# A change to a kernel

A Trainium2 kernel in Tile. Each change is traced through the code before it is run; then its result is given, and at the end why.

## The inputs

From the reference program:

~~~python
D_MODEL = 1024
BATCH = 1
SEQ = 512
DEPTH = 1
DEC_BATCH = 1
DEC_SEQ = 2048
PAST_LEN = 128
GRID_W = 64
D_MIX = D_MODEL
HEAD_DIM = 64
NA_HEADS = 4
NA_ROWS = 8
NA_COLS = 16
NA_WIDTH = NA_HEADS * HEAD_DIM
FN_GROUPS = 4
FN_GROUP_DIM = 64
FN_WIDTH = FN_GROUPS * FN_GROUP_DIM
MLA_HEADS = 4
MLA_Q_LORA = 256
MLA_KV_LORA = 128
MLA_NOPE = 64
MLA_ROPE = 32
MLA_V = 64
MLA_WIDTH = MLA_HEADS * MLA_V
MLA_Q_BLOCK = 128
ROPE_THETA = 10000.0
SGU_HEADS = 4
SGU_HEAD_DIM = 64
SGU_WIDTH = SGU_HEADS * SGU_HEAD_DIM
SGU_CHUNK = 128
D_IN = 3 * NA_WIDTH + FN_WIDTH + MLA_Q_LORA + MLA_KV_LORA + MLA_ROPE + 2 * SGU_WIDTH
D_FF = 2816
CONV_WIDTH = 3
ALPHA = (2 * DEPTH) ** 0.25
BETA = (8 * DEPTH) ** -0.25
LN_EPS = 1e-5
RMS_EPS = 1e-6
kernel_name = 'hymba_natten_fnet_mla_gmlp_encoder'
_drawn_inputs = setup_inputs
def setup_inputs(seed: int = 0) -> dict:
    key = jax.random.key(seed)
    ks = jax.random.split(key, 23)
    def nrm(k, shape, scale):
        return jax.random.normal(k, shape, jnp.float32) * scale
    L = DEPTH
    return {
        'x_prompt': nrm(ks[0], (BATCH, SEQ, D_MODEL), 1.0),
        'x_sample': nrm(ks[1], (DEC_BATCH, DEC_SEQ, D_MODEL), 1.0),
        'emb_ln_g': 1.0 + nrm(ks[2], (D_MODEL,), 0.05),
        'emb_ln_b': nrm(ks[3], (D_MODEL,), 0.02),
        'w_in': nrm(ks[4], (L, D_MODEL, D_IN), D_MODEL ** -0.5),
        'na_rpb': nrm(ks[5], (L, NA_HEADS, 2 * NA_ROWS - 1, 2 * NA_COLS - 1), 0.1),
        'mla_q_g': 1.0 + nrm(ks[6], (L, MLA_Q_LORA), 0.05),
        'w_uq': nrm(ks[7], (L, MLA_Q_LORA, MLA_HEADS, MLA_NOPE + MLA_ROPE), MLA_Q_LORA ** -0.5),
        'mla_kv_g': 1.0 + nrm(ks[8], (L, MLA_KV_LORA), 0.05),
        'w_ukv': nrm(ks[9], (L, MLA_KV_LORA, MLA_HEADS, MLA_NOPE + MLA_V), MLA_KV_LORA ** -0.5),
        'sgu_ln_g': 1.0 + nrm(ks[10], (L, SGU_WIDTH), 0.05),
        'sgu_ln_b': nrm(ks[11], (L, SGU_WIDTH), 0.02),
        'sgu_w': nrm(ks[12], (L, SGU_HEADS, SGU_CHUNK, SGU_CHUNK), SGU_CHUNK ** -0.5),
        'sgu_b': 1.0 + nrm(ks[13], (L, SGU_HEADS, SGU_CHUNK), 0.05),
        'w_out': nrm(ks[14], (L, D_MIX, D_MODEL), BETA * D_MIX ** -0.5),
        'ln1_g': 1.0 + nrm(ks[15], (L, D_MODEL), 0.05),
        'ln1_b': nrm(ks[16], (L, D_MODEL), 0.02),
        'w_up': nrm(ks[17], (L, D_MODEL, 2 * D_FF), D_MODEL ** -0.5),
        'conv_w': nrm(ks[18], (L, CONV_WIDTH, 2 * D_FF), 0.5),
        'conv_b': nrm(ks[19], (L, 2 * D_FF), 0.02),
        'w_down': nrm(ks[20], (L, D_FF, D_MODEL), BETA * D_FF ** -0.5),
        'ln2_g': 1.0 + nrm(ks[21], (L, D_MODEL), 0.05),
        'ln2_b': nrm(ks[22], (L, D_MODEL), 0.02),
    }
def setup_inputs(seed=0):
    import zlib
    import numpy as np
    out = dict(_drawn_inputs(seed))
    spreads = {}
    factors = {'emb_ln_b': 2.767,
     'na_rpb': 34.79,
     'mla_q_g': 8.0,
     'mla_kv_g': 8.0,
     'sgu_ln_g': 25.965,
     'sgu_ln_b': 45.545,
     'sgu_b': 18.979,
     'ln1_b': 2.792,
     'conv_b': 7.609,
     'ln2_b': 2.835}
    for name, (base, spread) in spreads.items():
        noise = np.random.default_rng([zlib.crc32(name.encode()), seed]).standard_normal(out[name].shape)
        drawn = base * np.exp(spread * noise) if base else spread * noise
        out[name] = __import__('jax').numpy.asarray(drawn.astype(out[name].dtype))
    for name, factor in factors.items():
        out[name] = (out[name] * factor).astype(out[name].dtype)
    return out
~~~

## The kernel

This version passes the check below. Parts that the changes do not touch are left out, as marked.

~~~python
import math
import numpy as np
import concourse.bass as bass
import concourse.tile as tile
from concourse import mybir
from concourse.masks import make_identity
F32 = mybir.dt.float32
F32R = mybir.dt.float32r
AF = mybir.ActivationFunctionType
ALU = mybir.AluOpType
AX = mybir.AxisListType
P = 128
D = 1024
KD = D // P
SEQS = ((0, 512), (1, 2048))
D_IN = 1952
D_FF = 2816
NF = D_FF // P
GRID_W = 64
ALPHA = 2.0 ** 0.25
LN_EPS = 1e-5
RMS_EPS = 1e-6
BIG = 1e30
RO = 5
RSZ = 800
NA_TYPES = {"A": (0, 384, 0), "B": (384, 512, -4), "C": (896, 384, -4), "P": (1280, 256, 0)}
NA_COLS = 1536
CW = (0, 8, 24, 32)
FF_BLOCKS = (((1, 0, 896),), ((1, 896, 896),), ((1, 1792, 256), (0, 0, 512)))
TOK0 = (2048, 0)
KEPT = (1, 2, 3, 5, 6)
XW = 900
HW = 450
def shape_constants():
# ... lines 35 to 39 left out
    c["rope_c"] = np.tile(np.concatenate([cos.T, cos.T], axis=0), (4, 1))
    c["rope_s"] = np.tile(np.concatenate([-sin.T, sin.T], axis=0), (4, 1))
    def cs(a, b, n):
        k = (a * b) % n
        th = 2.0 * np.pi * k.astype(np.float64) / n
        return np.cos(th), np.sin(th)
    i64, i128 = np.arange(64), np.arange(128)
    C, S = cs(i64[:, None], i64[None, :], 64)
# ... lines 48 to 52 left out
    C, S = cs(i128[:, None], i128[None, :], 128)
    c["dft1"] = np.concatenate([C, -S, S, C], axis=1)
    for s, T in SEQS:
        B = T // P
        CB = P // B
        p = np.arange(P)
        C, S = cs((p % B)[:, None], i128[None, :], T)
        c[f"tw{s}"] = np.concatenate([C, C, S, -S], axis=1)
        C, S = cs(np.arange(B)[:, None], np.arange(B)[None, :], B)
# ... lines 62 to 71 left out
        off, n, _ = NA_TYPES[t]
# ... lines 73 to 83 left out
def bcast(ap, n):
    return bass.AP(ap.tensor, ap.offset, [list(ap.ap[0]), [0, n]] + [list(x) for x in ap.ap[1:]])
def rows(ap, n=P):
    return bass.AP(ap.tensor, ap.offset, [[0, n]] + [list(x) for x in ap.ap])
class Builder:
    def __init__(self, tc, I, outs):
        self.tc, self.nc, self.I, self.outs = tc, tc.nc, I, outs
        self.uid = 0
    def t(self, pool, shape, tag, dt=F32, bufs=None):
        self.uid += 1
        kw = {} if bufs is None else {"bufs": bufs}
        return pool.tile(shape, dt, tag=tag, name=f"{tag}_{self.uid}", **kw)
    def load(self, out, in_):
        self.nc.sync.dma_start(out, in_)
    def store(self, out, in_):
        self.nc.sync.dma_start(out, in_)
    def hi(self, out, src, eng):
        nc = self.nc
        if eng == "act":
            nc.scalar.copy(out, src)
        elif eng == "dve":
            nc.vector.tensor_copy(out, src)
        else:
            nc.gpsimd.tensor_scalar(out, src, 1.0, 0.0, op0=ALU.mult, op1=ALU.add)
    def split(self, src, hi, lo, hi_eng="pool", lo_eng="pool"):
        nc = self.nc
        self.hi(hi, src, hi_eng)
        e = nc.gpsimd if lo_eng == "pool" else nc.vector
        e.tensor_tensor(lo, src, hi.bitcast(F32), op=ALU.subtract)
    def evac(self, ps, hi, lo):
        self.split(ps, hi, lo, "act", "dve")
    def mm3(self, ps, wh, wl, xh, xl, first, last):
        mm = self.nc.tensor.matmul
        mm(ps, wh, xh, start=first, stop=False)
        mm(ps, wh, xl, start=False, stop=False)
        mm(ps, wl, xh, start=False, stop=last)
    def rstd(self, small, out, var, eps, scale, tag):
        nc = self.nc
        s = self.t(small, list(out.shape), tag + "s")
        nc.scalar.activation(s, var, AF.Sqrt, bias=eps, scale=scale)
        nc.vector.reciprocal(out, s)
    def moments(self, small, x, tag):
        nc = self.nc
        st = self.t(small, [P, 2, 6], tag + "st")
        for i in range(2):
            nc.vector.bn_stats(st[:, i], x[:, i * 512:(i + 1) * 512])
        mv = self.t(small, [P, 2], tag + "mv")
        nc.vector.bn_aggr(mv, st)
        r = self.t(small, [P, 1], tag + "r")
        self.rstd(small, r, mv[:, 1:2], self.eps_ln, 1.0, tag)
        return mv[:, 0:1], r
    def normalize(self, small, x, tag):
        mu, r = self.moments(small, x, tag)
        self.nc.vector.tensor_scalar(x, x, mu, r, op0=ALU.subtract, op1=ALU.mult)
    def affine(self, x, g, b, eng="pool"):
        e = self.nc.gpsimd if eng == "pool" else self.nc.vector
        e.tensor_tensor(x, x, g, op=ALU.mult)
        e.tensor_tensor(x, x, b, op=ALU.add)
    def build(self):
        tc, nc, I = self.tc, self.nc, self.I
        with tc.tile_pool(name="cst", bufs=1, reuse_waits="tile") as cst, tc.tile_pool(name="scr", bufs=1, space=bass.MemoryType.DRAM) as scr:
# ... lines 145 to 150 left out
            def const(v, tag):
                a = self.t(cst, [P, 1], tag)
                nc.vector.memset(a, v)
                return a
# ... lines 155 to 178 left out
            with tc.tile_pool(name="arena", bufs=1, reuse_waits="tile") as self.A:
                self.phase1()
                psum = tc.tile_pool(name="p2p", bufs=1, space=bass.MemoryType.PSUM, reuse_waits="tile")
                self.pp = pp = psum.__enter__()
                mps = tc.tile_pool(name="mps", bufs=2, side="right", reuse_waits="tile")
                s1 = mps.__enter__()
                with tc.tile_pool(name="ffw", bufs=1, reuse_waits="tile") as w2, \
                        tc.tile_pool(name="ffs", bufs=2, reuse_waits="tile") as s2:
# ... lines 187 to 190 left out
                with tc.tile_pool(name="mls", bufs=2, reuse_waits="tile") as ms:
# ... lines 192 to 194 left out
                    wr = tc.tile_pool(name="wring", bufs=1, side="right", reuse_waits="tile")
                    self.wr = wr.__enter__()
                    self.wr2cm = tc.tile_pool(name="wring2", bufs=1, side="right", reuse_waits="tile")
# ... lines 198 to 208 left out
    def a(self, i, shape, dt=F32):
        return self.t(self.A, shape, f"a{i}", dt)
    def phase1(self):
        tc, nc, I = self.tc, self.nc, self.I
        w_in = I["w_in"][0].rearrange("(k p) n -> p k n", p=P)
        with tc.tile_pool(name="p1w", bufs=1, reuse_waits="tile") as wp, tc.tile_pool(name="p1x", bufs=1, reuse_waits="tile") as xp, \
                tc.tile_pool(name="p1s", bufs=2, reuse_waits="tile") as sp, \
                tc.tile_pool(name="p1p", bufs=1, space=bass.MemoryType.PSUM, reuse_waits="tile") as pp:
# ... lines 217 to 222 left out
            def load_w(i):
                f, c0, n = min(i, 13), max(i - 13, 0) * P, 32 if i == 15 else P
                s0 = src_off[i]
                raw = self.t(xp, [P, KD, P], "uv", bufs=2)
                self.load(raw[:, :, :n], w_in[:, :, s0:s0 + n])
                self.split(raw[:, :, :n], wh[f][:, :, c0:c0 + n], wl[f][:, :, c0:c0 + n], "act", "dve" if i > 4 and i % 2 else "pool")
# ... lines 229 to 232 left out
            def sgu_consts():
                self.load(sg, rows(I["sgu_ln_g"][0]))
                self.load(sb, rows(I["sgu_ln_b"][0]))
                for h in range(4):
                    self.load(bsb[64 * (h % 2):64 * (h % 2) + 64, h // 2], rows(I["sgu_b"][0, h], 64))
                wraw = self.t(xp, [P, 4, P], "uv", bufs=2)
                self.load(wraw, I["sgu_w"][0].rearrange("h p q -> p h q"))
                ps = self.t(pp, [P, 4, P], "tr", bufs=2)
                for h in range(4):
                    nc.tensor.transpose(ps[:, h], wraw[:, h], self.ident)
                nc.scalar.copy(wsT, ps)
            def bias_table():
                rt = self.t(xp, [4, RSZ // 32, 32], "uv", bufs=2)
                nc.vector.memset(rt, 0.0)
                self.load(rt[:, RO:RO + 15, 0:31], I["na_rpb"][0])
                nc.vector.tensor_scalar(rt, rt, -1.0, None, op0=ALU.mult)
                self.store(self.R, rt.rearrange("h a b -> h (a b)"))
            def conv_consts():
                raw = self.t(xp, [2 * NF, 4, P], "uv", bufs=2)
                for i in range(3):
                    self.load(raw[:, i], I["conv_w"][0, i].rearrange("(f p) -> f p", p=P))
                self.load(raw[:, 3], I["conv_b"][0].rearrange("(f p) -> f p", p=P))
                ps = self.t(pp, [P, 4, 2 * NF], "tr", bufs=2)
                for i in range(4):
                    nc.tensor.transpose(ps[:, i], raw[:, i], self.ident[:2 * NF, :2 * NF])
                nc.scalar.copy(self.cc, ps)
# ... lines 259 to 302 left out
            def turn(b):
                xh, xl = [], []
                for k in range(KD):
                    ps = self.t(pp, [P, 512], "tr", bufs=2)
                    for t in range(4):
                        nc.tensor.transpose(ps[:, t * P:(t + 1) * P], xs[b][t][:, k * P:(k + 1) * P], self.ident)
                    xh.append(self.t(xp, [P, 512], "xTh", F32R, bufs=9))
                    xl.append(self.t(xp, [P, 512], "xTl", F32R, bufs=9))
                    self.evac(ps, xh[k], xl[k])
                xT[b] = xh, xl
# ... lines 313 to 403 left out
        tc, nc, I, pp = self.tc, self.nc, self.I, self.pp
# ... lines 405 to 407 left out
        def scaled(raw, g, hi, lo):
            nc.gpsimd.tensor_scalar(hi, raw, g, 0.0, op0=ALU.mult, op1=ALU.add)
            nc.vector.scalar_tensor_tensor(lo, raw, g, hi.bitcast(F32), op0=ALU.mult, op1=ALU.subtract)
        uq = I["w_uq"][0].rearrange("(k p) h e -> p k h e", p=P)
        wraw = self.a(11, [P, 3, 512])
# ... lines 413 to 466 left out
                def qproj(m):
                    ps = self.t(pp, [P, 512], "s", bufs=3)
                    for k in range(2):
                        sl = slice(m * P, (m + 1) * P)
                        self.mm3(ps, uqh[:, k, sl], uql[:, k, sl], ch[:, k], cl[:, k], k == 0, k == 1)
                    return ps
# ... lines 473 to 522 left out
    def natten(self, nxt, before, small):
        with self.tc.tile_pool(name="naw", bufs=1, reuse_waits="tile") as wp, self.tc.tile_pool(name="nas", bufs=2, reuse_waits="tile") as sp:
            yield from self.natten_body(wp, sp, nxt, before, small)
    def natten_body(self, wp, sp, ahead, before, small):
        nc, I, pp = self.nc, self.I, self.pp
# ... lines 528 to 531 left out
        CFG = [dict(T=512, nr=8, types="P", ch0=(0,), lo=1280, n=256, ilo=(0, 0), nrep=(1, 1)),
# ... lines 533 to 536 left out
        def raw(s, j, i):
            if s == 0:
                if i == 0:
                    st["raw", j] = self.a((9, 6)[j], [P, 3, 512])
                a = st["raw", j][:, i]
                self.load(a, self.z[s][2 * i + j])
                return a
            a = self.a((3, 4)[cnt["raw"] % 2], [P, CFG[s]["T"]])
            cnt["raw"] += 1
            self.load(a, self.z[s][2 * i + j])
            return a
# ... lines 548 to 591 left out
        def table(s, j, c, hh):
            C = CFG[s]
# ... lines 594 to 610 left out
        def scores(u):
            s, j, c, hh, i = u
            C = CFG[s]
# ... lines 614 to 622 left out
            E = self.t(sp, [P, 512], "E", bufs=5)
# ... lines 624 to 632 left out
        def flip(u):
            s, j, c, hh, i = u
            C = CFG[s]
# ... lines 636 to 642 left out
            E = st.pop(("E", u))
# ... lines 644 to 650 left out
        def values(s, j, c, hh):
            C = CFG[s]
# ... lines 653 to 677 left out
        def turnover():
            st["cm"].__exit__(None, None, None)
            before.__exit__(None, None, None)
            st["cm"] = self.tc.tile_pool(name="nab", bufs=2, reuse_waits="tile")
            st["pool"] = st["cm"].__enter__()
            st["big"] = True
        st["cm"] = self.tc.tile_pool(name="nap", bufs=2, reuse_waits="tile")
        st["pool"], st["big"] = st["cm"].__enter__(), False
        LAG = 3
# ... lines 687 to 724 left out
    def fourier(self, wp, sp):
        tc, nc, I, pp = self.tc, self.nc, self.I, self.pp
        def table(name, n):
            raw = self.t(sp, [P, n], "A", bufs=2)
            self.load(raw, I[name])
            hi = self.t(wp, [P, n], "h_" + name, F32R)
            lo = self.t(wp, [P, n], "l_" + name, F32R)
            self.split(raw, hi, lo)
            return hi, lo
# ... lines 734 to 736 left out
        for s, T in SEQS:
            B = T // P
            CB = P // B
            tw = self.t(wp, [P, 512], "tw", bufs=2)
            self.load(tw, I[f"tw{s}"])
            for j in range(2):
# ... lines 743 to 763 left out
                for q4 in range(2 * nct // 4):
                    Yh = self.t(sp, [P, 4, 2, P], "Yh", F32R)
                    Yl = self.t(sp, [P, 4, 2, P], "Yl", F32R)
                    for q2 in range(2):
# ... lines 768 to 776 left out
                        A = self.t(sp, [P, 2, 2, P], "A", bufs=2)
# ... lines 778 to 797 left out
    def mla(self, sp):
        nc, pp = self.nc, self.pp
        QG = 256
        units = [(s, h, g, q) for s, T in SEQS[::-1] for h in range(4) for g in range(T // QG) for q in range(2)]
        K, V, Q, E, PT, PO = {}, {}, {}, {}, {}, {}
# ... lines 803 to 806 left out
        def slot(s, name, shape, dt):
            r = rings[s][name]
            i = r[cnt[name] % len(r)]
            cnt[name] += 1
            return self.a(i, shape, dt)
        def load_k(s, h, c):
            csl = slice(c * 512, c * 512 + 512)
            raw = self.t(sp, [P, 512], "raw", bufs=3)
            self.load(raw[0:64], self.K[s][h // 2, 64 * (h % 2):64 * (h % 2) + 64, csl])
            self.load(raw[64:96], self.Kr[s][:, csl])
            if c % 2 == 0:
                K[s, h] = K.get((s, h), []) + [slot(s, "K", [96, 2, min(2, nk(s)), 512], F32R)]
            k = K[s, h][c // 2][:, :, c % 2]
            self.split(raw[0:96], k[:, 0], k[:, 1], "act", "dve" if h == 0 else "pool")
            K[s, h, c] = k
        def load_v(s, h):
# ... lines 823 to 829 left out
            for c in range(n):
                raw = self.t(sp, [P, 4, 64], "raw", bufs=3)
                self.load(raw, self.V[s][c * 512:c * 512 + 512, 64 * h:64 * h + 64].rearrange("(t p) e -> p t e", p=P))
                t4 = slice(4 * c, 4 * c + 4)
                self.split(raw, v[:, t4, 0], v[:, t4, 1], "act", "pool")
            V[s, h] = v
        def load_q(s, h, g):
            gsl = slice(g * QG, g * QG + QG)
            raw = self.t(sp, [P, QG], "raw", bufs=3)
            self.load(raw[0:64], self.Q[s][h // 2, 64 * (h % 2):64 * (h % 2) + 64, gsl])
            self.load(raw[64:96], self.Q[s][2, 32 * h:32 * h + 32, gsl])
            q = self.t(sp, [96, 2, QG], "Q", F32R, bufs=3)
            self.split(raw[0:96], q[:, 0], q[:, 1])
            Q[s, h, g] = q
        def scores(u, c):
# ... lines 845 to 857 left out
        def softmax(u):
# ... lines 859 to 861 left out
            if nk(s) > 1:
                m = self.t(sp, [P, 1], "mm", bufs=6)
                nc.vector.tensor_reduce(m, E[u][1], axis=AX.X, op=ALU.max)
            nm = self.t(sp, [P, 1], "mnm", bufs=6)
# ... lines 866 to 871 left out
        def turn(u, c):
# ... lines 873 to 879 left out
            for k in range(4):
                kk = c * 4 + k
                nc.tensor.transpose(pt[:, k], e[:, kk * P:(kk + 1) * P], self.ident)
            if c == 0 and nk(s) > 1 and q == 0:
                pf = self.t(sp, [P, 4, P], "pf", bufs=1)
                nc.scalar.copy(pf, pt)
                self.split(pf, ph, pl)
            else:
                self.evac(pt, ph, pl)
        def values(grp, c):
            s, h, g = grp
            n = nk(s)
            if c == 0:
                PO[grp] = self.t(pp, [P, QG], "o", bufs=2)
            ph, pl = PT.pop((s, h, g, c))
            for k in range(4):
                v = V[s, h][:, 4 * c + k].rearrange("p a d -> p (a d)")
                nc.tensor.matmul(PO[grp], v, ph[:, k], start=c == 0 and k == 0, stop=False)
                nc.tensor.matmul(PO[grp], v, pl[:, k], start=False, stop=c == n - 1 and k == 3)
        def finish(grp):
            s, h, g = grp
            po = PO.pop(grp)
            hb = self.t(sp, [64, QG], "mhb", bufs=1)
            nc.scalar.copy(hb, po[64:128])
            o = self.t(sp, [64, QG], "om", bufs=1)
            nc.vector.tensor_tensor(o, po[0:64], hb, op=ALU.add)
            self.store(self.mix[s][512 + 64 * h:512 + 64 * h + 64, g * QG:g * QG + QG], o)
        lag = (5, 2)
        N = len(units)
        turns, outs = {}, {}
        for i, u in enumerate(units):
            y = i + lag[u[0]]
            turns.setdefault(y, []).append(u)
            if u[3] == 1:
                outs.setdefault(y + 1, []).append(u[:3])
        seen = set()
        def once(f, *a):
            if (f, a) not in seen:
                seen.add((f, a))
                f(*a)
# ... lines 920 to 924 left out
        for x in range(max(outs) + 1):
# ... lines 926 to 928 left out
            if a:
# ... lines 930 to 937 left out
                if (g, q) == (0, 1):
                    once(load_v, s, h)
                    n = (s, h + 1) if h < 3 else (s - 1, 0)
                    if n[0] >= 0:
                        for c in range(min(2, nk(n[0]))):
                            once(load_k, *n, c)
                if s == 1 and h == 2 and (g, q) == (0, 0):
                    self.load_wout()
            for c in range(4):
                if a and c < nk(a[0]):
                    scores(a, c)
                if b and c < nk(b[0]):
                    turn(b, c)
                if p and c < nk(p[0]):
                    values(p, c)
            if a:
# ... lines 954 to 957 left out
    def wtile(self):
        return self.t(self.wr, [P, KD, P], "w", F32R, bufs=12)
    def wraw(self, src):
        raw = self.t(self.wr, [P, KD, P], "wraw", bufs=2)
        self.load(raw, src)
        return raw
    def load_wout(self):
        H = D // 2
        self.W = {}
        wo = self.I["w_out"][0].rearrange("(k p) (a n) -> p k a n", p=P, a=KD)
        flat = lambda a: a.rearrange("p k n -> p (k n)")
        rest = self.halves((10, 12))
        for k in range(KD):
            raw = flat(self.wraw(wo[:, k]))
            for h in range(2):
                u = flat(self.wtile()) if k < 6 else next(rest)
                self.split(raw[:, h * H:(h + 1) * H], u[:, :H], u[:, H:], "act", "pool")
                self.W[k, h] = u
    def halves(self, slots):
        for i in slots:
            t = self.a(i, [P, 2, D], F32R)
            for h in range(2):
                yield t[:, h]
    def place(self, t):
        return (1, t) if t < 16 else (0, t - 16)
    def mix_ops(self, t):
        s, i = self.place(t)
        raw = self.wraw(self.mix[s].rearrange("(k p) t -> p k t", p=P)[:, :, i * P:(i + 1) * P])
        o = self.a((8, 9, 11)[t % 3], [P, 2, KD, P], F32R)
        for h in range(2):
            ks = slice(h * KD // 2, (h + 1) * KD // 2)
            self.split(raw[:, ks], o[:, 0, ks], o[:, 1, ks], "act", ("dve", "pool")[h])
        return o
    def outproj_head(self):
        self.G = {}
        for t in range(2):
            self.G[t] = self.mix_ops(t)
            yield
    def outproj(self, head):
        nc, I, pp, add = self.nc, self.I, self.pp, self.add
        H = D // 2
        with self.tc.tile_pool(name="p3", bufs=2, reuse_waits="tile") as sp:
            G, W, X, NT = self.G, self.W, {}, 20
            def fetch(t):
                s, i = self.place(t)
                X[t] = self.t(sp, [P, D], "x", bufs=3)
                self.load(X[t], self.y1[s][i * P:(i + 1) * P])
            def norm(t, x):
                s, i = self.place(t)
                mu, r = self.moments(sp, x, "ln1")
                nr = self.t(sp, [P, 1], "ln1n")
                nc.vector.tensor_scalar(nr, mu, r, -1.0, op0=ALU.mult, op1=ALU.mult)
                nc.scalar.activation(x, x, AF.Identity, bias=nr, scale=r)
                add("dve", x, x, g_bc, ALU.mult)
                add("pool", x, x, b_bc, ALU.add)
                self.store(self.x2[s][i * P:(i + 1) * P], x)
            def project(t):
                x, g = X.pop(t), G.pop(t)
                ps = [self.t(pp, [P, 512], tag, bufs=3) for tag in "st"]
                for h in range(2):
                    for k in range(KD):
                        u = W[k, h]
                        self.mm3(ps[h], g[:, 0, k], g[:, 1, k], u[:, :H], u[:, H:], k == 0, k == KD - 1)
                    a = x[:, h * H:(h + 1) * H]
                    nc.vector.scalar_tensor_tensor(a, a, ALPHA, ps[h], op0=ALU.mult, op1=ALU.add)
                norm(t, x)
            fetch(0)
            for t in range(NT):
                if t + 1 < NT:
                    fetch(t + 1)
                    if t + 1 not in G:
                        G[t + 1] = self.mix_ops(t + 1)
                if t == 0:
# ... lines 1031 to 1035 left out
    def ffn_up(self):
        tc, nc, I, pp = self.tc, self.nc, self.I, self.pp
        wup = I["w_up"][0].rearrange("(k p) n -> p k n", p=P)
        cw, cb = self.cc, self.cc[:, 3]
        KH = KD // 2
        names = ("B11", "T2", "T1", "T3", "B21", "T4", "B22")
        self.fhcm = tc.tile_pool(name="fh", bufs=1, side="right", reuse_waits="tile")
        fh = self.fhcm.__enter__()
        with tc.tile_pool(name="xo", bufs=1, reuse_waits="tile") as xo, tc.tile_pool(name="fu", bufs=1, reuse_waits="tile") as sp:
            X = {}
            def add(eng, out, a, b, op):
                (nc.gpsimd if eng == "pool" else nc.vector).tensor_tensor(out, a, b, op=op)
            def half(w):
                return (w // 2 + 1) // 2 * 2
            def operand(name, k, hw, src, lo_eng):
                self.split(src, X[name, 0][:, k, :hw], X[name, 1][:, k, :hw], "act", lo_eng)
            def operands(bi):
                segs = FF_BLOCKS[bi]
                w = sum(n + 2 for _, _, n in segs)
                hw = half(w)
                src = [None] * (2 * hw)
                c = 0
                for s, t0, n in segs:
                    for row in range(max(t0 - 1, 0), min(t0 + n + 1, SEQS[s][1])):
                        src[c + row - t0 + 1] = s, row
                    c += n + 2
                halves = []
                slot = 0
                for i in range(2):
                    cols = src[i * hw:(i + 1) * hw]
                    zeros = [c for c in range(hw) if cols[c] is None]
                    pieces, c = [], 0
                    while c < hw:
                        if cols[c] is None:
                            c += 1
                            continue
                        n = 1
                        while n < P and c + n < hw and cols[c + n] == (cols[c][0], cols[c][1] + n):
                            n += 1
                        pieces.append((slot, n, c) + cols[c])
                        slot += 1
                        c += n
                    halves.append((zeros, pieces))
                for name in names:
                    for i in range(2):
                        X[name, i] = self.t(xo, [P, KH, HW], f"{name}{i}", F32R)
                for k in range(KH):
                    xs = [self.t(self.wr2, [P, 8, P], "xs", bufs=2) for _ in range(2)]
                    for h, (_, pieces) in [(h, x) for h in range(2) for x in halves]:
                        i = 0
                        while i < len(pieces):
                            at, n, c, s, row = pieces[i]
                            x2 = self.x2[s].rearrange("t (h k e) -> t h k e", h=2, k=KH)[:, h, k]
                            m = 1
                            while n == P and i + m < len(pieces) and pieces[i + m][1] == P and pieces[i + m][3:] == (s, row + m * P):
                                m += 1
                            if m > 1:
                                self.load(xs[h][:, at:at + m], x2[row:row + m * P].rearrange("(t p) e -> p t e", p=P))
                            else:
                                self.load(xs[h][:n, at], x2[row:row + n])
                            i += m
                    def quarter(h, i, tag):
                        ps = self.t(pp, [P, 512], tag, bufs=3 if tag == "t" else 2)
                        zeros, pieces = halves[i]
                        for z in zeros:
                            nc.vector.memset(ps[:, z:z + 1], 0.0)
                        for at, n, c, _, _ in pieces:
                            nc.tensor.transpose(ps[:, c:c + n], xs[h][:n, at], self.ident[:n, :n])
                        return ps[:, :hw]
                    t = [self.t(sp, [P, HW], "u", bufs=5)[:, :hw] for _ in range(4)]
                    b11 = quarter(0, 0, "o")
                    operand("B11", k, hw, b11, "dve")
                    b12 = self.t(sp, [P, HW], "u", bufs=5)[:, :hw]
                    nc.scalar.copy(b12, quarter(0, 1, "o"))
                    add("dve", t[0], b12, b11, ALU.subtract)
                    b21 = quarter(1, 0, "t")
                    operand("B21", k, hw, b21, "dve")
                    b22 = quarter(1, 1, "t")
                    add("dve", t[1], b22, t[0], ALU.subtract)
                    add("dve", t[2], b22, b12, ALU.subtract)
                    add("dve", t[3], b21, t[1], ALU.subtract)
                    operand("T1", k, hw, t[0], "pool")
                    operand("T2", k, hw, t[1], "pool")
                    operand("T3", k, hw, t[2], "pool")
                    operand("T4", k, hw, t[3], "pool")
                    operand("B22", k, hw, b22, "dve")
                return segs, w, hw
            def weights(f):
                g = self.wraw(wup[:, :, f * P:f * P + P])
                v = self.t(self.wr2, [P, KD, P], "wraw2", bufs=2)
                self.load(v, wup[:, :, (NF + f) * P:(NF + f) * P + P])
                a11, a12, a21, a22 = g[:, :KH], g[:, KH:], v[:, :KH], v[:, KH:]
                s1, s2, s3, s4 = [self.t(self.wr2, [P, KH, P], "s", bufs=4) for _ in range(4)]
                add("pool", s1, a21, a22, ALU.add)
                add("dve", s2, s1, a11, ALU.subtract)
                add("pool", s3, a11, a21, ALU.subtract)
                add("dve", s4, a12, s2, ALU.subtract)
                out = []
                for i, x in enumerate((a11, s2, s1, s3, a12, a22, s4)):
                    u = self.wtile()
                    self.split(x, u[:, :KH], u[:, KH:], "act", "dve" if f < 2 and i % 2 == 0 else "pool")
                    if i in KEPT:
                        self.store(self.wu[f, KEPT.index(i)], u.bitcast(F32).rearrange("p k n -> p (k n)"))
                    out.append(u)
                return out
            def weights_again(f):
                g = self.wraw(wup[:, :, f * P:f * P + P])
                out = []
                for i in range(7):
                    u = self.wtile()
                    if i in KEPT:
                        self.load(u.bitcast(F32).rearrange("p k n -> p (k n)"), self.wu[f, KEPT.index(i)])
                    else:
                        h = slice(0, KH) if i == 0 else slice(KH, KD)
                        self.split(g[:, h], u[:, :KH], u[:, KH:], "act", "pool")
                    out.append(u)
                return out
            def product(ps, u, name, hw, first, last):
                xh, xl = X[name, 0], X[name, 1]
                mm = nc.tensor.matmul
                for k in range(KH):
                    a, b = u[:, k], u[:, KH + k]
                    mm(ps[:, :hw], a, xh[:, k, :hw], start=first and k == 0, stop=False, skip_group_check=True)
                    mm(ps[:, :hw], a, xl[:, k, :hw], start=False, stop=False, skip_group_check=True)
                    mm(ps[:, :hw], b, xh[:, k, :hw], start=False, stop=last and k == KH - 1, skip_group_check=True)
            def conv(hb, ft, n):
                c = self.t(fh, [P, XW], "h", bufs=5)
                nc.scalar.activation(c[:, :n], hb[:, 0:n], AF.Identity, bias=cb[:, ft:ft + 1], scale=cw[:, 0, ft:ft + 1])
                nc.vector.scalar_tensor_tensor(c[:, :n], hb[:, 1:n + 1], cw[:, 1, ft:ft + 1], c[:, :n], op0=ALU.mult, op1=ALU.add)
                nc.vector.scalar_tensor_tensor(c[:, :n], hb[:, 2:n + 2], cw[:, 2, ft:ft + 1], c[:, :n], op0=ALU.mult, op1=ALU.add)
                return c
            def features(bi, f, W):
                segs, w, hw = meta[bi]
                A11, S2, S1, S3, A12, A22, S4 = W
                bank = lambda tag: self.t(pp, [P, 512], tag, bufs=3)
                tmp = lambda: self.t(sp, [P, HW], "u", bufs=5)[:, :hw]
                x = bank("s")
                product(x, A11, "B11", hw, True, False)
                p1 = tmp()
                nc.scalar.copy(p1, x[:, :hw])
                y = bank("t")
                product(y, S2, "T2", hw, True, False)
                u2 = tmp()
                add("dve", u2, y[:, :hw], p1, ALU.add)
                z = bank("s")
                product(z, S1, "T1", hw, True, False)
                product(y, S3, "T3", hw, False, False)
                u3 = tmp()
                add("dve", u3, y[:, :hw], p1, ALU.add)
                product(x, A12, "B21", hw, False, True)
                hg = self.t(fh, [P, XW], "h", bufs=5)
                hv = self.t(fh, [P, XW], "h", bufs=5)
                nc.scalar.copy(hg[:, :hw], x[:, :hw])
                add("dve", hv[:, hw:2 * hw], z[:, :hw], u3, ALU.add)
                product(y, A22, "T4", hw, False, True)
                add("dve", hv[:, :hw], y[:, :hw], p1, ALU.add)
                product(z, S4, "B22", hw, False, True)
                add("dve", hg[:, hw:2 * hw], z[:, :hw], u2, ALU.add)
                n = w - 2
                c0, c1 = conv(hg, f, n), conv(hv, NF + f, n)
                nc.scalar.activation(c0[:, :n], c0[:, :n], AF.Gelu_apprx_tanh)
                nc.vector.tensor_tensor(c0[:, :n], c0[:, :n], c1[:, :n], op=ALU.mult)
                col = 0
                for s, t0, m in segs:
                    tok = t0 + TOK0[s]
                    self.store(self.g[f][:, tok:tok + m], c0[:, col:col + m])
                    col += m + 2
            meta = {}
            down_ops = self.down_ops()
            for bi in range(len(FF_BLOCKS)):
                meta[bi] = operands(bi)
                for f in range(NF):
                    W = weights_again(f) if bi else weights(f)
                    if bi:
                        next(down_ops, None)
                        next(down_ops, None)
                    if bi == len(FF_BLOCKS) - 1 and f == NF - 1:
                        self.down_head()
                    features(bi, f, W)
    def add(self, eng, out, a, b, op):
        (self.nc.gpsimd if eng == "pool" else self.nc.vector).tensor_tensor(out, a, b, op=op)
    def wdown(self, f):
        return self.I["w_down"][0].rearrange("(f p) (a n) -> p f a n", p=P, a=KD)[:, f]
    def gdown(self, h, k0, n, p):
        return self.g.rearrange("(h f) p t -> p h f t", h=2)[:, h, k0:k0 + n, 2 * p * P:2 * (p + 1) * P]
    def down_ops(self):
        add, H, FH = self.add, D // 2, NF // 2
        flat = lambda a: a.rearrange("p k n -> p (k n)")
        for k in range(FH):
            raw = []
            for h in range(2):
                raw.append(self.t(self.wr2, [P, KD, P], "wraw2", bufs=2))
                self.load(raw[h], self.wdown(h * FH + k))
            (b11, b12), (b21, b22) = [(flat(r)[:, :H], flat(r)[:, H:]) for r in raw]
            if k:
                t1, t2, t3, t4 = [self.t(self.wr2, [P, H], "s", bufs=4) for _ in range(4)]
                add("pool", t1, b12, b11, ALU.subtract)
                add("dve", t2, b22, t1, ALU.subtract)
                add("pool", t3, b22, b12, ALU.subtract)
                add("dve", t4, b21, t2, ALU.subtract)
            for i, x in enumerate((b11, t2, t1, t3, b21, t4, b22) if k else (b11, b12, b21, b22)):
                o = self.t(self.wr2, [P, D], "xs", F32R, bufs=2)
                self.split(x, o[:, :H], o[:, H:], "act", "pool")
                self.store(self.wd[k, i], o.bitcast(F32))
                yield
    def down_unit(self, unit, k, i):
        u = unit.rearrange("p k n -> p (k n)")
        self.load(u.bitcast(F32), self.wd[k, i])
        return u
    def plain_gate(self, p, raw, ops):
        for h in range(2):
            self.load(raw[:, h], self.gdown(h, 0, 1, p))
        for i in range(4):
            self.split(raw[:, i % 2, :, i // 2 * P:(i // 2 + 1) * P], ops[i][:, 0], ops[i][:, 1], "act", "dve")
    def down_fetch(self, p, pool, tag, bufs):
        x = [self.t(pool, [P, D], tag, bufs=bufs) for _ in range(2)]
        for i in range(2):
            s, t = (1, 2 * p + i) if p < 8 else (0, 2 * p + i - 16)
            self.load(x[i], self.x2[s][t * P:(t + 1) * P])
        return x
    def down_head(self):
        wr2 = self.wr2
        self.head_w = [self.down_unit(self.wtile(), 0, i) for i in range(4)]
        raw = self.t(wr2, [P, 2, 1, 2 * P], "wraw2", bufs=2)
        ops = self.t(wr2, [P, 4, 2, 1, P], "wraw2", F32R, bufs=2)
        self.head_g = [[ops[:, i] for i in range(4)]]
        self.plain_gate(0, raw, self.head_g[0])
        self.head_x = self.down_fetch(0, wr2, "xs", 2)
        raw = self.t(wr2, [P, 2, 1, 2 * P], "s", bufs=4)
        ops = [self.t(wr2, [P, 2, 2, 1, P], "s", F32R, bufs=4) for _ in range(2)]
        self.head_g.append([ops[i // 2][:, i % 2] for i in range(4)])
        self.plain_gate(1, raw, self.head_g[1])
    def ffn_down(self):
        nc, I, pp, add = self.nc, self.I, self.pp, self.add
        FH, H = NF // 2, D // 2
        NP = 5
        chunks = [(0,)] + [(k, k + 1) for k in range(1, FH, 2)]
        place = lambda i: (1, i) if i < 16 else (0, i - 16)
        with self.tc.tile_pool(name="fd", bufs=1, reuse_waits="tile") as sp:
            cnt = [4]
            def unit():
                cnt[0] += 1
                if (cnt[0] - 1) % 18 < 12:
                    return self.wtile()
                return self.t(sp, [P, KD, P], "wd", F32R, bufs=6)
            def gate(p, ks):
                n = len(ks)
                raw = self.t(sp, [P, 2, 2, 2 * P], "graw", bufs=2)[:, :, :n]
                for h in range(2):
# ... lines 1285 to 1294 left out
                for i, x in enumerate((a11, s2, s1, s3, a12, a22, s4) if n > 1 else (a11, a12, a21, a22)):
                    o = self.t(sp, [P, 2, 2, P], "go", F32R, bufs=14)[:, :, :n]
                    self.split(x, o[:, 0], o[:, 1], "act", "pool" if i % 2 else "dve")
                    out.append(o)
                return out
            def fetch(p):
                x = self.head_x if p == 0 else self.down_fetch(p, *((sp, "x", 2 * NP - 2) if p % NP else (self.wr2, "xs", 2)))
                return x
            def epilogue(t, x):
# ... lines 1304 to 1329 left out
            def bank(tag):
                return self.t(pp, [P, 512], tag, bufs=2 if tag == "o" else 3)
            def product(ps, G, W, first, last):
                for n, u in enumerate(W):
                    uh, ul = u[:, :H], u[:, H:]
                    mm = lambda a, b, st, sp_: nc.tensor.matmul(ps, a, b, start=st, stop=sp_, skip_group_check=True)
                    mm(G[:, 0, n], uh, first and n == 0, False)
                    mm(G[:, 0, n], ul, False, False)
                    mm(G[:, 1, n], uh, False, last and n == len(W) - 1)
            def gather(a, ps, init=False):
                if init:
                    nc.vector.scalar_tensor_tensor(a, a, ALPHA, ps, op0=ALU.mult, op1=ALU.add)
                else:
                    add("dve", a, a, ps, ALU.add)
            def plain(p, G, W, init, fin):
                for i in range(2):
                    for j in range(2):
                        ps = bank("st"[j])
                        for k in range(2):
                            product(ps, G[2 * i + k], [W[0, 2 * k + j]], k == 0, k == 1)
                            if i == 1:
                                yield
                        gather(xt[p][i][:, j * H:(j + 1) * H], ps, init)
                    if fin:
                        epilogue(2 * p + i, xt[p][i])
            def combine(p, G, W, ks, init, copy, adds, fin):
                x = xt[p]
                (x11, x12), (x21, x22) = [(a[:, :H], a[:, H:]) for a in x[:2]]
                X, Y, Z = bank("s"), bank("t"), bank("o")
                prod = lambda ps, i, first, last: product(ps, G[i], [W[k, i] for k in ks], first, last)
                prod(X, 0, True, False)
                if copy:
                    x.append(self.t(s2, [P, H], "xc", bufs=NP))
                    nc.scalar.copy(x[2], X)
                else:
# ... lines 1365 to 1390 left out
            NC = len(chunks)
# ... lines 1392 to 1399 left out
            def prepare(i):
                for k in chunks[i % NC]:
                    for j in range(7 if k else 4):
                        got[i, k, j] = self.down_unit(unit(), k, j)
                        yield
            G = dict(zip(jobs, self.head_g))
            xt = {}
            for n, (i, p) in enumerate(jobs):
                c = i % NC
                ks = chunks[c]
                if 0 < n < len(jobs) - 1:
                    i2, p2 = jobs[n + 1]
                    G[i2, p2] = gate(p2, chunks[i2 % NC])
                if i == start[p]:
                    xt[p] = fetch(p)
                if n == 0:
                    self.fhcm.__exit__(None, None, None)
                    s2cm = self.tc.tile_pool(name="fd2", bufs=1, reuse_waits="tile")
# ... lines 1418 to 1423 left out
                if n == 0 or jobs[n - 1][0] != i:
                    pending = prepare(i + 1) if i + 1 < steps else iter(())
                    for _ in range(18 - (7 * len(ks) if c else 4)):
                        next(pending, None)
                last = n + 1 == len(jobs) or jobs[n + 1][0] != i
                W = {(k, j): got[i, k, j] for k in ks for j in range(7 if c else 4)}
                init, fin = i == start[p], i == start[p] + NC - 1
# ... lines 1431 to 1435 left out
                for _ in run:
                    if last:
                        next(pending, None)
                if last:
                    for _ in pending:
                        pass
            s2cm.__exit__(None, None, None)
_INS = ['x_prompt', 'x_sample', 'emb_ln_g', 'emb_ln_b', 'w_in', 'na_rpb', 'mla_q_g', 'w_uq', 'mla_kv_g', 'w_ukv',
        'sgu_ln_g', 'sgu_ln_b', 'sgu_w', 'sgu_b', 'w_out', 'ln1_g', 'ln1_b', 'w_up', 'conv_w', 'conv_b', 'w_down',
        'ln2_g', 'ln2_b']
_OUTS = [((1, 512, 1024), 'float32'), ((1, 2048, 1024), 'float32')]
def kernel(**inputs):
# ... lines 1448 to 1450 left out
    arrays, I, outs = {}, {}, []
    host = {name: np.ascontiguousarray(inputs[name]) for name in _INS}
    host.update(shape_constants())
    for name, a in host.items():
        arrays[f"in_{name}_dram"] = a
        I[name] = nc.dram_tensor(f"in_{name}_dram", a.shape, mybir.dt.from_np(a.dtype), kind="ExternalInput").ap()
    for i, (shape, dtype) in enumerate(_OUTS):
        outs.append(nc.dram_tensor(f"out_{i}_dram", shape, mybir.dt.from_np(np.dtype(dtype)), kind="ExternalOutput").ap())
# ... lines 1459 to 1463 left out
~~~

## The check

Each version is built for the chip and then run in the instruction-level simulator with its race detector on. The run must end, and the outputs must be finite and agree with the reference within bounds. A version can fail by a data race, a semaphore race, a deadlock, NaN or inf, wrong values, a read of memory that it has not written, or a refusal by the build. The simulator fills memory that was never written with NaN and refuses most reads of bytes that still belong to an earlier tile. Tile gives a tile its slot at its first write; tiles of one tag take their slots in the order in which the code first writes them, while other ready work may be reordered; a deadlock over slots is found when the kernel is built.

## Change 1, to the kernel above

~~~diff
--- before.py
+++ after.py
@@ -1048,8 +1048,9 @@
             def half(w):
                 return (w // 2 + 1) // 2 * 2
             def operand(name, k, hw, src, lo_eng):
-                self.split(src, X[name, 0][:, k, :hw], X[name, 1][:, k, :hw], "act", lo_eng)
-            def operands(bi):
+                x = X[name, k]
+                self.split(src, x[:, 0, :hw], x[:, 1, :hw], "act", lo_eng)
+            def prefetch(bi):
                 segs = FF_BLOCKS[bi]
                 w = sum(n + 2 for _, _, n in segs)
                 hw = half(w)
@@ -1076,24 +1077,33 @@
                         slot += 1
                         c += n
                     halves.append((zeros, pieces))
-                for name in names:
-                    for i in range(2):
-                        X[name, i] = self.t(xo, [P, KH, HW], f"{name}{i}", F32R)
+                staged[bi] = halves, hw, []
+                meta[bi] = segs, w, hw
+                for k in range(2):
+                    rows_of(bi, k)
+            def rows_of(bi, k):
+                halves, hw, xs = staged[bi]
+                tiles = [self.t(self.wr2, [P, 8, P], ("xs", "wraw2")[k % 2], bufs=2) for _ in range(2)]
+                xs.append(tiles)
+                for h, (_, pieces) in [(h, x) for h in range(2) for x in halves]:
+                    i = 0
+                    while i < len(pieces):
+                        at, n, c, s, row = pieces[i]
+                        x2 = self.x2[s].rearrange("t (h k e) -> t h k e", h=2, k=KH)[:, h, k]
+                        m = 1
+                        while n == P and i + m < len(pieces) and pieces[i + m][1] == P and pieces[i + m][3:] == (s, row + m * P):
+                            m += 1
+                        if m > 1:
+                            self.load(tiles[h][:, at:at + m], x2[row:row + m * P].rearrange("(t p) e -> p t e", p=P))
+                        else:
+                            self.load(tiles[h][:n, at], x2[row:row + n])
+                        i += m
+            def operands(bi):
+                halves, hw, staging = staged[bi]
                 for k in range(KH):
-                    xs = [self.t(self.wr2, [P, 8, P], "xs", bufs=2) for _ in range(2)]
-                    for h, (_, pieces) in [(h, x) for h in range(2) for x in halves]:
-                        i = 0
-                        while i < len(pieces):
-                            at, n, c, s, row = pieces[i]
-                            x2 = self.x2[s].rearrange("t (h k e) -> t h k e", h=2, k=KH)[:, h, k]
-                            m = 1
-                            while n == P and i + m < len(pieces) and pieces[i + m][1] == P and pieces[i + m][3:] == (s, row + m * P):
-                                m += 1
-                            if m > 1:
-                                self.load(xs[h][:, at:at + m], x2[row:row + m * P].rearrange("(t p) e -> p t e", p=P))
-                            else:
-                                self.load(xs[h][:n, at], x2[row:row + n])
-                            i += m
+                    xs = staging[k]
+                    for name in names:
+                        X[name, k] = self.t(xo, [P, 2, HW], f"{name}{k}", F32R)
                     def quarter(h, i, tag):
                         ps = self.t(pp, [P, 512], tag, bufs=3 if tag == "t" else 2)
                         zeros, pieces = halves[i]
@@ -1119,7 +1129,8 @@
                     operand("T3", k, hw, t[2], "pool")
                     operand("T4", k, hw, t[3], "pool")
                     operand("B22", k, hw, b22, "dve")
-                return segs, w, hw
+                    if k + 2 < KH:
+                        rows_of(bi, k + 2)
             def weights(f):
                 g = self.wraw(wup[:, :, f * P:f * P + P])
                 v = self.t(self.wr2, [P, KD, P], "wraw2", bufs=2)
@@ -1151,13 +1162,13 @@
                     out.append(u)
                 return out
             def product(ps, u, name, hw, first, last):
-                xh, xl = X[name, 0], X[name, 1]
                 mm = nc.tensor.matmul
                 for k in range(KH):
+                    xh, xl = X[name, k][:, 0, :hw], X[name, k][:, 1, :hw]
                     a, b = u[:, k], u[:, KH + k]
-                    mm(ps[:, :hw], a, xh[:, k, :hw], start=first and k == 0, stop=False, skip_group_check=True)
-                    mm(ps[:, :hw], a, xl[:, k, :hw], start=False, stop=False, skip_group_check=True)
-                    mm(ps[:, :hw], b, xh[:, k, :hw], start=False, stop=last and k == KH - 1, skip_group_check=True)
+                    mm(ps[:, :hw], a, xh, start=first and k == 0, stop=False, skip_group_check=True)
+                    mm(ps[:, :hw], a, xl, start=False, stop=False, skip_group_check=True)
+                    mm(ps[:, :hw], b, xh, start=False, stop=last and k == KH - 1, skip_group_check=True)
             def conv(hb, ft, n):
                 c = self.t(fh, [P, XW], "h", bufs=5)
                 nc.scalar.activation(c[:, :n], hb[:, 0:n], AF.Identity, bias=cb[:, ft:ft + 1], scale=cw[:, 0, ft:ft + 1])
@@ -1200,16 +1211,21 @@
                     tok = t0 + TOK0[s]
                     self.store(self.g[f][:, tok:tok + m], c0[:, col:col + m])
                     col += m + 2
-            meta = {}
+            meta, staged = {}, {}
             down_ops = self.down_ops()
+            prefetch(0)
             for bi in range(len(FF_BLOCKS)):
-                meta[bi] = operands(bi)
+                ahead = weights_again(0) if bi else weights(0)
+                operands(bi)
+                last = bi == len(FF_BLOCKS) - 1
                 for f in range(NF):
-                    W = weights_again(f) if bi else weights(f)
-                    if bi:
-                        next(down_ops, None)
-                        next(down_ops, None)
-                    if bi == len(FF_BLOCKS) - 1 and f == NF - 1:
+                    if f == NF - 1 and not last:
+                        prefetch(bi + 1)
+                    W = ahead if f == 0 else weights_again(f) if bi else weights(f)
+                    if bi and f < NF - 1:
+                        for _ in range(3 if f % 2 else 2):
+                            next(down_ops, None)
+                    if last and f == NF - 1:
                         self.down_head()
                     features(bi, f, W)
     def add(self, eng, out, a, b, op):
~~~

### Trace

1. Hunks in order.
 - `operand`: `X[name, k]` is now `[P, 2, HW]`, hi and lo on the middle axis.
 - `prefetch`/`rows_of`: split out of `operands`. Odd `k` stages rows in `wraw2` (bufs 2) and even `k` in `xs` (bufs 2). `prefetch` issues `k` = 0 and 1.
 - `operands`: takes its row tiles from `staging[k]` and makes `X[name, k]` for each `k`. Pool `xo`, bufs 1, tags `f"{name}{k}"`.
 - End of each `k` with `k + 2 < KH`: `rows_of(bi, k + 2)`; the return is gone.
 - `product`: reads `X[name, k][:, 0/1, :hw]`.
 - Driver: `prefetch(0)`, then `ahead`, `operands(bi)`, `prefetch(bi + 1)` at `f == NF - 1`, and `down_ops` at 2 or 3 steps for `f < NF - 1`.

2. Shapes and space. The old X was 7 x 2 tiles of 4 x 450 fp32, or 7 x 2 x 7200 = 100800 bytes. The new X is 7 x 4 tiles of 2 x 450 fp32, or 7 x 4 x 3600 = 100800 bytes. A row tile `[P, 8, P]` is 4096 bytes, equal to the existing `wraw2` tile `[P, KD, P]` with KD = 8. No tag grows. Tags such as "B110" and "T10" stay distinct: the names all differ before the final digit, which is always one of 0 to 3.

3. Numbers in `product`. Old `xh[:, k, :hw]` and new `X[name, k][:, 0, :hw]` name the same values; `xl` likewise. Start and stop flags are unchanged. `operand` writes both planes for every name at every `k`: B11, B21, T1 to T4 and B22, which are the seven names. Every read is therefore of written bytes. `meta` and `staged` are bound before `prefetch(0)` is called, and the closures look them up late.

4. Are the operands legal? ACT reads PSUM or SBUF for `hi`. DVE takes `lo` whenever the source is a PSUM quarter (B11, B21 and B22 pass "dve"). Pool takes only T1 to T4, which live in SBUF `u` tiles. The Trainium skill's PSUM page says GpSimd cannot touch PSUM, and no new line asks it to.

5. First block. `wraw2` order: rows(0,1) h0, rows(0,1) h1, `v` of `weights(0)`, rows(0,3) h0, rows(0,3) h1. Can `v` get a slot? It needs one k=1 row tile released, by the transposes of `operands(0)` at k=1. Those need PSUM tags `o` and `t`, tag `u`, and fresh X tiles. No product of this block precedes them, so nothing in that chain depends on `weights(0)`. The ready transposes may run past the waiting load. `v` is then read by the adds and splits into 7 of 12 `w` slots, needing only `outproj` to be finished with its tiles, and frees its slot for rows(0,3). The chain ends; this trip moves.

6. Middle trips, f = 1 to 20 of block 0. Each `weights(f)` takes one `wraw2` tile and releases it after its splits. No row tile is outstanding after `operands(0)`.

7. Last trip, bi = 0, f = 21. `if f == NF - 1 and not last: prefetch(bi + 1)` runs before `W = ... weights(f)`. Block 1 has w = 898 and hw = 450, and both halves have pieces. `rows_of(1, 1)` therefore loads both `wraw2` tiles, R0 (h=0) and R1 (h=1). Then `weights(21)` does `v = self.t(self.wr2, [P, KD, P], "wraw2", bufs=2)` and loads it. By the order of first writes within a tag, R0 and R1 hold both slots ahead of `v`, so `v` waits until R0 or R1 is released.

8. Who releases R1? The k=1 transposes in `quarter(1, ...)`, which write PSUM tag `t`. In the order of `t`, the bank `y` of `features(0, 21)` comes first. `product(y, S2, "T2", ...)` needs S2, from `s2 = s1 - a11` with `s1 = a21 + a22`, both halves of `v`. R1 waits on `v`.

9. Who releases R0? The transposes of `quarter(0, 0)` and `quarter(0, 1)` at k=1, third and fourth in tag `o`, bufs 2, for this block. They need the k=0 banks b11 and b12 released. Could b11 be stuck on X? `operand("B11", 0, ...)` needs the old `X["B11", 0]`, last read by `product(x, A11, "B11", ...)` of f = 21. A11 comes from `g` alone, so that product can run without `v`. The X slot does not close a cycle here.

10. The other reader closes it. The k=0 bank of b12 is read by `nc.scalar.copy(b12, quarter(0, 1, "o"))`, which first-writes a tile of tag `u`. Before it in tag `u` come `p1`, `u2` and `u3` of `features(0, 21)`. `u2` is written by `add("dve", u2, y[:, :hw], p1, ALU.add)`, needing `y`, hence S2, hence `v`. So the b12 copy cannot be first-written before `v` has landed. Bank b11 is also read by `add("dve", t[0], b12, b11, ALU.subtract)`, which needs b12. Neither `o` bank is freed, the k=1 transposes never start, and R0 stays held.

11. Full loop: `v` load -> slot of R0 or R1 -> k=1 transposes -> an `o` bank (R0) or the `t` bank behind `y` (R1) -> `u` tiles behind `u2`, or `y` itself -> S2 -> s1 -> `v`. Reordering ready work cannot break it, since each link is a data dependency or the first-write order of a tag.

12. Second boundary. In block 1 the steps are 11 x 2 + 10 x 3 = 52; 4 + 6 x 7 = 46, so six of seven pieces of k=7 are written and `b22`, in a `wraw2` tile, is still unsplit when `prefetch(2)` wants that slot. The split writes an `xs` tile ordered after rows(2,2), whose h0 tile can be freed by `o` transposes alone. This one is not shown to close a cycle. `weights_again(21)` uses no `wraw2`.

13. Ordering through DRAM: x2 rows are read by Tile-tracked loads after `outproj`'s stores, and the prefetch adds no writer. No race or value fault appears.

14. Weighing: values, shapes, space and engines hold. The cycle at block 0, f = 21 is met on every schedule and should be found when slots are assigned at build. Forecast: deadlock over slots.

Verdict before the run: it deadlocks (chance of passing: 4 in 100).

### Result

The version deadlocked.

~~~text
DeadlockException: Deadlock detected!
Tile xs_3792_18773 (needed by I-18778, InstDMACopy from kernel.py::97) is waiting for a slot of tag 'xs' of pool 'wring2' (bufs=2); all of that tag's slots are held by xs_3741_18532, xs_3791_18772.
Tile wraw_3857_19079 (needed by I-19080, InstDMACopy from kernel.py::97) is waiting for a slot of tag 'wraw' of pool 'wring' (bufs=2); all of that tag's slots are held by wraw_3744_18551, wraw_3767_18699.
Tile wraw2_3745_18553 (needed by I-18554, InstDMACopy from kernel.py::97) is waiting for a slot of tag 'wraw2' of pool 'wring2' (bufs=2); all of that tag's slots are held by wraw2_3742_18541, wraw2_3743_18542.
Tile o_3804_18793 (needed by I-18794, InstMatmult from kernel.py::1113) is waiting for a slot of tag 'o' of pool 'p2p' (bufs=2); all of that tag's slots are held by o_3786_18728, o_3788_18736.
If the tiles on a line above must be live at the same time, raise bufs= for their tag or give some of them another tag.
  line 1475, in kernel: with tile.TileContext(nc, schedule_with_timeline_sim=True) as tc:
~~~

## Trying a fix

Steps 7 to 11 found this. Row tiles wraw2_3742 and wraw2_3743 hold both slots ahead of `v`, wraw2_3745. The `o` holders o_3786 and o_3788 are the k=0 banks of step 10; o_3804 is k=1. A repair must first-write `v` before `prefetch(bi + 1)`.

~~~diff
--- before.py
+++ after.py
@@ -1220,7 +1220,7 @@
                 last = bi == len(FF_BLOCKS) - 1
                 for f in range(NF):
+                    W = ahead if f == 0 else weights_again(f) if bi else weights(f)
                     if f == NF - 1 and not last:
                         prefetch(bi + 1)
-                    W = ahead if f == 0 else weights_again(f) if bi else weights(f)
                     if bi and f < NF - 1:
                         for _ in range(3 if f % 2 else 2):
~~~

`v` of f = 21 now precedes both row tiles. Its splits free it without the next block's transposes, so R1 follows. At the second boundary R1 waits for R0's release or the `b22` split, whose `xs` tile needs only k=2 h0 transposes through `o`; no cycle is visible. The row tile waiting on `v` gives up some prefetch distance. Remaining risks are that boundary and space: 28 tiles of 3600 bytes may pad to 3616, adding 448 bytes. Chance of passing: 82 in 100.

The patched version passed the check.

The run confirms that the patch cures the slot deadlock; no second fault showed, and the version was not run on a chip. "must first-write `v`" is too strong: a third `wraw2` slot, if space allowed, would also break the cycle. "needs only k=2 h0 transposes" leaves out the h1 row tile of k=2, placed first after k=0's `t` transposes.

## Why change 1 failed

The rule that decides it is the stated one: tiles of one tag are first written in code order, and here the release of both borrowed slots depended on the tile queued behind them. The link through tag `u` is reasoned from the code, since the message names no such tile.

Before the change the row tiles used only `xs`, and they were made inside `operands`, after `features(bi, 21, W)` in the code. In block 0 `wraw2` carried nothing but each trip's `v`, so no row tile could stand ahead of it.

On a chip. The build stops while the instructions are being ordered, so no program exists and nothing reaches a chip.

The trace in hindsight. Steps 7 to 11 decided it, and they hold: they put `v` behind both row tiles, then followed the k=1 transposes to the `o` banks, to tag `u` and back to S2.

The result settles step 5 as well: the waiting `v` is that of f = 21, and the first block's `wraw2` tiles had been released, so its prefetch closed no cycle. Step 12's doubt recounts correctly: 52 steps against 46 leave the `b22` piece of k=7. The patched version keeps that arrangement at block 2 and builds, so it closes no cycle.

To carry over. When a prefetch borrows a tag that another producer also uses, write out the tag's first-write order at each block boundary, and check that enough of the borrowed tiles to give the tile queued behind them a slot can be released without anything computed from that tile, following PSUM banks and scratch tags too.
